# A change to a kernel

A Trainium2 kernel in Tile. Each change is traced through the code before it is run; then its result is given, and at the end why.

## The inputs

From the reference program:

~~~python
D_MODEL = 1024
BATCH = 1
SEQ = 512
DEPTH = 1
DEC_BATCH = 1
DEC_SEQ = 2048
PAST_LEN = 128
N_HEADS = 8
QK_NOPE = 64
QK_ROPE = 32
V_DIM = 64
Q_RANK = 256
KV_RANK = 128
ATTN_W = N_HEADS * V_DIM
Q_BLOCK = 128
ROPE_THETA = 10000.0
SSM_W = D_MODEL // 2
SSM_GROUP = 16
SSM_GROUPS = SSM_W // SSM_GROUP
SSM_STATE = 64
N_DIR = 2
DT_MIN = 1e-3
DT_MAX = 1e-1
IN_W = Q_RANK + KV_RANK + QK_ROPE + SSM_W
MIX_W = ATTN_W + SSM_W
D_FF = 4 * D_MODEL
EPS = 1e-6
kernel_name = "hymba_s5_mla_encoder"
_first_inputs = setup_inputs
_narrow_inputs = setup_inputs
~~~

The reference program's inputs, by name, type and shape:

~~~text
x_prompt: float32 [1, 512, 1024]
x_sample: float32 [1, 2048, 1024]
norm1_g: float32 [1, 1024]
w_in: float32 [1, 1024, 928]
q_norm_g: float32 [1, 256]
w_uq: float32 [1, 256, 768]
kv_norm_g: float32 [1, 128]
w_ukv: float32 [1, 128, 1024]
lam_re: float32 [1, 2, 32, 64]
lam_im: float32 [1, 2, 32, 64]
log_dt: float32 [1, 2, 32]
b_re: float32 [1, 2, 32, 64, 16]
b_im: float32 [1, 2, 32, 64, 16]
c_re: float32 [1, 2, 32, 16, 64]
c_im: float32 [1, 2, 32, 16, 64]
d_skip: float32 [1, 512]
w_glu: float32 [1, 512, 512]
b_glu: float32 [1, 512]
attn_out_g: float32 [1, 512]
ssm_out_g: float32 [1, 512]
w_out: float32 [1, 1024, 1024]
norm2_g: float32 [1, 1024]
w_mlp1: float32 [1, 1024, 4096]
w_mlp2: float32 [1, 4096, 1024]
final_g: float32 [1024]
~~~

## The kernel

This version passes the check below. Parts that the changes do not touch are left out, as marked.

~~~python
from contextlib import ExitStack
import numpy as np
import concourse.bass as bass
import concourse.tile as tile
from concourse import mybir
F32 = mybir.dt.float32
F32R = mybir.dt.float32r
AF = mybir.ActivationFunctionType
ALU = mybir.AluOpType
AX = mybir.AxisListType
PSUM = bass.MemoryType.PSUM
D = 1024
TP, TS = 512, 2048
T = TP + TS
NB = T // 512
# ... lines 16 to 18 left out
SCALE = 1.0 / float(np.sqrt(96.0))
NJ = 322
FF = 4096
NG = 2
# ... lines 23 to 25 left out
WAIT = 14
DVE_SUM = (2, 4)
POOL_X = ()
GLU_AT = 20
GLU_LAG = 0.0
QB = 1
SPARE = True
PT = 2
MX = 3
HB = 10
SSM_COST = 6.5
V_AT = 6
UR = 3
QR = 2
E_STT = False
N2, N3 = 10, 6
K_AT = 2
S0, S1 = 5, 30
S0F = 9
# ... lines 45 to 64 left out
NW, NW2 = 4, 4
LP = 100
N2A = 2
QKV = [("k", 0), ("q", 4), ("v", 0), ("q", 5), ("k", 1), ("v", 1), ("q", 0), ("k", 2), ("v", 2), ("q", 1),
       ("k", 3), ("v", 3), ("q", 2), ("q", 3)]
UH = 10
QO = 2
QP = 3
CX = 4
CB = 1
A1_COST = 5.2
DEC_SB = True
SPY = 1
MANUAL = (ENG.PE, ENG.Activation, ENG.DVE, ENG.Pool, ENG.SP)
def order(n):
    return np.arange(n).reshape(n // 8, 8).T.reshape(-1)
def result(gen):
    while True:
# ... lines 83 to 86 left out
def paced(state):
    while state:
# ... lines 89 to 96 left out
class Later:
# ... lines 98 to 101 left out
    def add(self, n, f):
        while len(self.due) < n:
            self.due.append([])
        self.due[n - 1].append(f)
    def step(self):
        for f in self.due.pop(0) if self.due else ():
            f()
class Weights:
# ... lines 110 to 112 left out
        self.raw, self.tiles = {}, {}
        self.n = [0, 0, 0]
        self.clock = self.used = 0
    def load(self, upto):
        while self.n[0] < min(upto, len(self.srcs)):
# ... lines 118 to 121 left out
    def cast(self, upto):
        while self.n[1] < min(upto, len(self.srcs)):
# ... lines 124 to 127 left out
            self.build.hi(wh, self.raw[i])
            self.tiles[i] = (wh, wl)
            self.n[1] += 1
    def rest(self, upto):
        while self.n[2] < min(upto, len(self.srcs)):
# ... lines 133 to 135 left out
            self.build.lo(wl, self.raw.pop(i), wh, self.srcs[i][1])
            self.n[2] += 1
    def tick(self):
        c = self.clock
        if c % 1 == 0:
            self.rest(int(c) + self.LO)
# ... lines 142 to 145 left out
    def take(self):
        self.rest(self.used + 1)
        self.used += 1
        return self.tiles.pop(self.used - 1)
class Build:
# ... lines 151 to 153 left out
    def dma(self, out, in_):
        self.nc.sync.dma_start(out=out, in_=in_)
    def hi(self, out, in_, **kw):
        self.nc.scalar.activation(out, in_, AF.Copy, **kw)
    def lo(self, out, in_, hi, eng=None):
        (eng or self.nc.vector).tensor_tensor(out, in_, hi.bitcast(F32), ALU.subtract)
    def mm3(self, ps, wh, wl, xh, xl, start=True, stop=True):
        mm = self.nc.tensor.matmul
        mm(ps, wh, xh, start=start, stop=False)
        mm(ps, wh, xl, start=False, stop=False)
        mm(ps, wl, xh, start=False, stop=stop)
    def pool(self, es, side, name, bufs, psum=False):
        kw = {"space": PSUM} if psum else {}
        return es.enter_context(self.tc.tile_pool(name=name, bufs=bufs, side=side, **kw))
# ... lines 168 to 181 left out
    def columns(self, sq, dim, ps_pool, sp, ptag, keep=None, by=None):
# ... lines 183 to 187 left out
        c = sp.tile([128, n], F32, tag="stcol", name="stcol") if keep is None else keep
# ... lines 189 to 206 left out
    def rstd(self, sq, dim, ps_pool, sp, ptag, keep=None, by=None):
        c = yield from self.columns(sq, dim, ps_pool, sp, ptag, keep, by)
        for _ in range(RS):
            yield
        return self.spread(c, ps_pool, ptag)
    def load_w(self, pool, raw_pool, name, nk, cols, step, gains=None, between=None):
        wh = pool.tile([128, nk, cols], F32R, name=name + "h")
        wl = pool.tile([128, nk, cols], F32R, name=name + "l")
        for k in range(0, nk, step):
            raw = raw_pool.tile([128, step, cols], F32, tag="wraw", name="wraw")
            self.dma(raw, self.i[name][:, k:k + step])
            if between is not None:
                between(k)
            if gains is None:
                self.hi(wh[:, k:k + step], raw)
                self.lo(wl[:, k:k + step], raw, wh[:, k:k + step])
                continue
            for j in range(step):
                g = gains[:, k + j:k + j + 1]
                self.hi(wh[:, k + j], raw[:, j], scale=g)
                self.nc.vector.scalar_tensor_tensor(wl[:, k + j], raw[:, j], g, wh[:, k + j].bitcast(F32),
                                                    ALU.mult, ALU.subtract)
        return wh, wl
    def ssum(self, x, n, sp, tag):
        nc = self.nc
        w = x.shape[-1]
        sq = sp.tile([128, n, w], F32, tag=tag, name=tag)
# ... lines 234 to 236 left out
        while m > 1:
# ... lines 238 to 240 left out
    def project_u(self, es):
        nc = self.nc
        S = "right"
        wp = self.pool(es, S, "uw", 1)
        rp = self.pool(es, S, "ur", UR)
# ... lines 246 to 248 left out
        sp = self.pool(es, S, "us", 1)
        pm = self.pool(es, S, "up", 6, True)
        pst = self.pool(es, S, "uq", 1, True)
        xh, xl = [], []
        def split_x(k):
            h_ = xp.tile([128, 512], F32R, tag="xh", name="xh")
            l_ = xp.tile([128, 512], F32R, tag="xl", name="xl")
            self.hi(h_, x[:, k])
            self.lo(l_, x[:, k], h_)
# ... lines 258 to 263 left out
        wh, wl = self.load_w(wp, rp, "w_u", 8, 512, 1, self.g1, first_x)
        yield 0.0
        for b in range(NB):
# ... lines 267 to 273 left out
            acc = sp.tile([128, 512], F32, tag="acc", name="acc", bufs=2)
            add = nc.vector if b in DVE_SUM else nc.gpsimd
            for k in range(8):
                sq = acc if k == 0 else sp.tile([128, 512], F32, tag="sq", name="sq", bufs=4)
# ... lines 278 to 280 left out
            r = result(self.rstd(acc, D, pst, sp, "stat", self.rsc[:, b]))
            rs = sp.tile([128, 512], F32, tag="rs", name="rs", bufs=2)
            nc.scalar.activation(rs, r, AF.Copy)
            self.dma(self.rs1[b:b + 1], rs[0:1])
            for ms in ((0, 1), (2, 3)):
                todo = [(m, pm.tile([128, 512], F32, tag="mm", name="mm")) for m in ms]
                for k in range(8):
                    for m, ps in todo:
                        c = slice(128 * m, 128 * m + 128)
                        self.mm3(ps, wh[:, k, c], wl[:, k, c], xh[k], xl[k], k == 0, k == 7)
# ... lines 291 to 302 left out
    def project_qkv(self, es):
        nc = self.nc
        S = "right"
        wp = self.pool(es, S, "qw", 1)
        sp = self.pool(es, S, "qs", 1)
        op = self.pool(es, S, "qo", QO)
        pm = self.pool(es, S, "qp", 3, True)
        rp = self.pool(es, S, "qr", QR)
        with ExitStack() as es_c:
            cp = self.pool(es_c, S, "cw", 1)
            xr = self.pool(es_c, S, "cx", CX)
            xp = self.pool(es_c, S, "ch", HB)
            wh, wl = self.load_w(cp, rp, "w_c", 8, 448, 1, self.g1)
            kvh, kvl = self.load_w(wp, rp, "w_ukv", 1, 1024, 1)
            uqh, uql = self.load_w(wp, rp, "w_uq", 2, 768, 1)
            c, xs, normed = {}, {}, [-1]
            def load_x(n):
                if n < 2 * NB:
                    xs[n] = []
                    for k in range(0, 8, 2):
                        x = xr.tile([128, 2, 256], F32, tag="x", name="x")
                        self.dma(x, self.i["xT"][:, k:k + 2, 256 * n:256 * n + 256])
                        xs[n] += [x[:, 0], x[:, 1]]
            def latents(b):
                later = Later()
                rs = cp.tile([128, 512], F32, tag="rs", name="rs")
                self.dma(rs, self.rs1[b:b + 1].to_broadcast([128, 512]))
                for n in (2 * b, 2 * b + 1):
                    t0 = 256 * (n % 2)
                    x, xh, xl = xs.pop(n), [], []
                    for k in range(8):
                        h_ = xp.tile([128, 256], F32R, tag="xh", name="xh")
                        l_ = xp.tile([128, 256], F32R, tag="xl", name="xl")
                        self.hi(h_, x[k])
                        later.add(1, lambda k=k, h_=h_, l_=l_: self.lo(l_, x[k], h_))
                        xh.append(h_)
                        xl.append(l_)
                        later.step()
                        yield 0.4
                    later.step()
                    load_x(n + 1)
                    for m in (2, 0, 1, 3):
                        mm = 64 if m == 3 else 128
                        ps = pm.tile([128, 512], F32, tag="mm", name="mm")[0:mm, 0:256]
                        w_ = slice(128 * m, 128 * m + mm)
                        for k in range(8):
                            self.mm3(ps, wh[:, k, w_], wl[:, k, w_], xh[k], xl[k], k == 0, k == 7)
                            if k % 2:
                                later.step()
                                yield 0.65
                        if n == 2 * b:
                            while m < 3 and normed[0] < b - 1:
                                yield 0.65
                            if m == 2:
                                c[b] = [None] * 4
                            c[b][m] = sp.tile([128, 512], F32, tag=f"c{m}", name=f"c{m}", bufs=2 if m == 3 else 1)
                        def out(m=m, mm=mm, ps=ps, t0=t0):
                            d = c[b][m][0:mm, t0:t0 + 256]
                            if m < 3:
                                self.hi(d, ps)
                            else:
                                nc.vector.tensor_tensor(d, ps, rs[0:mm, t0:t0 + 256], ALU.mult)
                        later.add(2, out)
                while later:
                    later.step()
                    yield 0.4
            load_x(0)
            yield 1.0
            yield from latents(0)
            for b in range(NB - 1):
                part = self.qkv(b, c, normed, sp, op, pm, (kvh, kvl, uqh, uql))
                yield from paced([[0.0, 0, part, None], [0.0, 1, latents(b + 1), None]])
        yield from self.qkv(NB - 1, c, normed, sp, op, pm, (kvh, kvl, uqh, uql))
    def qkv(self, b, c, normed, sp, op, pm, weights):
        nc = self.nc
        V, S, GP = nc.vector, nc.scalar, nc.gpsimd
        kvh, kvl, uqh, uql = weights
        cols = lambda m: slice(m * 128, (m + 1) * 128)
        later = Later()
        c = c.pop(b)
        def step(cost):
            later.step()
            return cost
        tok = slice(b * 512, (b + 1) * 512)
        cq_t = sp.tile([128, 512], F32, tag="cos", name="cos")
        sn_t = sp.tile([128, 512], F32, tag="sin", name="sin")
        sk_t = sp.tile([64, 512], F32, tag="sik", name="sik")
        self.dma(cq_t, self.i["cosT"][:, tok])
        self.dma(sn_t, self.i["sinT"][:, tok])
        self.dma(sk_t[32:64], self.i["sinK"][:, tok])
        tmp = lambda n: sp.tile([128, 512], F32, tag=f"r{n}", name=f"r{n}")
        sq = [tmp(n) for n in range(3)]
        for k in (2, 0, 1):
            S.activation(sq[k], c[k], AF.Square)
            yield 0.5
        GP.tensor_tensor(sq[0], sq[0], sq[1], ALU.add)
        split = {}
        for n, (ks, gains, dim) in enumerate((((2,), self.gkv, 128), ((0, 1), self.gq, 256))):
            r = self.rstd(sq[ks[0]], dim, pm, sp, "mm", None, self.rsc[:, b])
            while True:
                try:
                    next(r)
                except StopIteration as e:
                    r = e.value
                    break
                yield 0.8
            for j, k in enumerate(ks):
                ch = sp.tile([128, 512], F32R, tag=f"ch{k}", name=f"ch{k}")
                cl = sp.tile([128, 512], F32R, tag=f"cl{k}", name=f"cl{k}")
                V.scalar_tensor_tensor(c[k], c[k], gains[:, j:j + 1], r, ALU.mult, ALU.mult)
                split[k] = ch, cl
                later.add(1, lambda ch=ch, k=k: self.hi(ch, c[k]))
                later.add(2, lambda cl=cl, ch=ch, k=k: self.lo(cl, c[k], ch))
                yield step(0.8)
        for _ in range(3):
            yield step(0.6)
        normed[0] = b
        (ckh, ckl), cq = split[2], [split[0], split[1]]
        turn = [0]
        def put(ps, shape, parts, view, store):
            turn[0] += 1
            via = turn[0] % PT == 0
            t = {}
            def first():
                t["o"] = o = op.tile(shape, F32R, tag="qk", name="qk")
                t["hl"] = h_, l_ = parts(o)
                t["x"] = ps
                if via:
                    t["x"] = op.tile([128, 512], F32, tag="ev", name="ev")
                    S.activation(t["x"], ps, AF.Copy)
                self.hi(h_, view(t["x"]))
            def second():
                self.lo(t["hl"][1], view(t["x"]), t["hl"][0], GP if via else V)
            later.add(EV, first)
            later.add(EV + 1, second)
            later.add(EV + 3, lambda: store(t["o"].bitcast(F32)))
        def put_rows(ps, store):
            put(ps, [128, 2, 512], lambda o: (o[:, 0], o[:, 1]), lambda x: x, store)
        kr = c[3]
        t1, t2 = tmp(0)[0:32], tmp(1)[0:32]
        ko = op.tile([32, 2, 512], F32R, tag="ro", name="kro", bufs=1)
        V.tensor_tensor(t1, kr[0:32], cq_t[0:32], ALU.mult)
        V.tensor_tensor(t2, kr[32:64], sk_t[32:64], ALU.mult)
        V.tensor_tensor(t1, t1, t2, ALU.add)
        later.add(1, lambda: self.hi(ko[:, 0], t1))
        later.add(2, lambda: self.lo(ko[:, 1], t1, ko[:, 0]))
        later.add(4, lambda: self.dma(self.Kr[b], ko.bitcast(F32)))
        yield step(1.2)
        rp_ = []
        for kind, m in QKV:
            ps = pm.tile([128, 512], F32, tag="mm", name="mm")
            if kind == "k":
                self.mm3(ps, kvh[:, 0, cols(m)], kvl[:, 0, cols(m)], ckh, ckl)
                put_rows(ps, lambda o, m=m: self.dma(self.Ks[b][2 * m:2 * m + 2], o))
            elif kind == "v":
                tt = slice(m * 128, (m + 1) * 128)
                self.mm3(ps, ckh[:, tt], ckl[:, tt], kvh[:, 0, 512:], kvl[:, 0, 512:])
                put(ps, [128, 4, 4, 64], lambda o: (o[:, :, 1:3], o[:, :, 0:4:3]),
                    lambda x: x.rearrange("p (a e d) -> p a e d", a=4, e=2),
                    lambda o, m=m: self.dma(self.Vs[b][m], o.rearrange("p a (e s) d -> p (a e) (s d)", e=2)))
            else:
                for k in range(2):
                    self.mm3(ps, uqh[:, k, cols(m)], uql[:, k, cols(m)], *cq[k], k == 0, k == 1)
                if m < 4:
                    put_rows(ps, lambda o, m=m: self.dma(self.Qn[b][2 * m:2 * m + 2], o))
                else:
                    c_, s_ = tmp(2 * m - 8), tmp(2 * m - 7)
                    later.add(EV, lambda c_=c_, ps=ps: V.tensor_tensor(c_, ps, cq_t, ALU.mult))
                    later.add(EV, lambda s_=s_, ps=ps: V.tensor_tensor(s_, ps, sn_t, ALU.mult))
                    rp_.append((c_, s_))
                    if m == 5:
# ... lines 474 to 476 left out
                        def rope(r_, x):
                            o = op.tile([128, 2, 512], F32R, tag="ro", name="qr", bufs=1)
                            self.hi(o[:, 0], x)
                            later.add(2, lambda: self.lo(o[:, 1], x, o[:, 0], GP))
# ... lines 481 to 483 left out
            yield step(1.1)
            yield step(1.1)
        while later:
            yield step(0.8)
# ... lines 488 to 496 left out
    def ssm_prep(self, kp, tp):
        nc = self.nc
        V, S = nc.vector, nc.scalar
        def t32(name, pool=tp, n=32):
            return pool.tile([128, n], F32, name=name)
# ... lines 502 to 509 stand in the diff
        V.tensor_tensor(zi, lim, dt, ALU.mult)
        S.activation(er, zr, AF.Exp)
        q, r = t32("q"), t32("r")
        V.tensor_scalar(q, zi, float(1 / (2 * np.pi)), 12582912.0, ALU.mult, ALU.add)
        V.tensor_scalar(q, q, 12582912.0, None, ALU.subtract)
        c1 = 6.28125
        c2 = float(np.float32(np.round((2 * np.pi - c1) * 2 ** 21) / 2 ** 21))
        c3 = float(np.float32(2 * np.pi - c1 - c2))
# ... lines 518 to 521 left out
        sn, cs = t32("sn"), t32("cs")
        S.activation(sn, r, AF.Sin)
        S.activation(cs, r, AF.Sin, scale=0.5)
# ... lines 525 to 533 left out
        while w < 8:
            bc = lambda c: P[:, c, :, w:w + 1].to_broadcast([128, 32, w])
            sl = slice(1, w + 1)
            dl = slice(w + 1, 2 * w + 1)
# ... lines 538 to 540 left out
        e8 = tp.tile([128, 2, 32], F32, name="e8")
        ca, sa = cs, sn
        for s in range(3):
            t1 = t32("sqa")
            dst_c, dst_s = (e8[:, 0], e8[:, 1]) if s == 2 else (t32(f"c{s}"), t32(f"s{s}"))
# ... lines 546 to 561 left out
        bc = lambda c: e8[:, c].unsqueeze(2).to_broadcast([128, 32, 8])
# ... lines 563 to 565 left out
        den, am = t32("den"), t32("am")
# ... lines 567 to 585 left out
        for d in range(2):
            ds = slice(64 * d, 64 * d + 64)
            V.tensor_copy(self.Cz[ds, 0, :, d], C[ds, 0])
            V.tensor_scalar(self.Cz[ds, 1, :, d], C[ds, 1], -1.0, None, ALU.mult)
        self.Dc = kp.tile([128, 32], F32, name="Dc")
        self.dma(self.Dc, self.i["Dm"])
        self.mask = kp.tile([128, NJ], F32, name="mask")
        self.dma(self.mask, self.i["mask"])
        self.Es = kp.tile([128, 2, 32, ES], F32, name="Es")
# ... lines 595 to 602 stand in the diff
        while w < 512:
            if w < ES:
                bc = lambda c: st_[:, c].unsqueeze(2).to_broadcast([128, 32, w])
                self.cmul(E[:, 0, :, w:2 * w], E[:, 1, :, w:2 * w], E[:, 0, :, 0:w], E[:, 1, :, 0:w],
                          bc(0), bc(1), (te[:, 0, :, 0:w], te[:, 1, :, 0:w]), (V, nc.gpsimd))
            else:
                n = EW.index(w)
                V.tensor_copy(self.Ek[:, n, 0:2], st_)
                V.tensor_scalar(self.Ek[:, n, 2], st_[:, 1], -1.0, None, ALU.mult)
            t1, nx = t32("sqe"), tp.tile([128, 2, 32], F32, tag="nx", name="nx")
            V.tensor_tensor(t1, st_[:, 1], st_[:, 1], ALU.mult)
            V.tensor_tensor(nx[:, 0], st_[:, 0], st_[:, 0], ALU.mult)
            V.tensor_tensor(nx[:, 0], nx[:, 0], t1, ALU.subtract)
            V.scalar_tensor_tensor(nx[:, 1], st_[:, 0], 2.0, st_[:, 1], ALU.mult, ALU.mult)
            V.tensor_copy(st_, nx)
            w *= 2
            yield
    def ssm(self, es):
        tc, nc = self.tc, self.nc
        V, S, GP, PE = nc.vector, nc.scalar, nc.gpsimd, nc.tensor
        L = "left"
        bp = self.pool(es, L, "sb", 1)
        wp = self.pool(es, L, "sw", 2)
        gp = self.pool(es, L, "sg", 2)
        ps_y = self.pool(es, L, "spy", 1, True)
        Ub = [bp.tile([128, NJ], F32, name=f"U{n}") for n in range(2)]
# ... lines 629 to 631 left out
        def prep(gb):
            gs = slice(NG * gb, NG * gb + NG)
# ... lines 634 to 636 left out
            flat = lambda x: x.rearrange("p c g t h -> p c g (t h)")
# ... lines 638 to 657 left out
            def kernel_rows():
                Mf = flat(t["M"])
                t["kw"] = kw = ps_y.tile([128, NG, 2, 16], F32, tag="y", name="kw")
                for g in range(NG):
                    gg = NG * gb + g
                    z = kw[0:16, g, 1]
                    PE.matmul(kw[:, g], Mf[:, 0, g], self.Cz[:, 0, gg], start=True, stop=False)
                    for c in range(2):
                        PE.matmul(z, Mf[:, c, g, 112:128], self.Cz[:, c, gg, 0], start=False, stop=False)
                    PE.matmul(z, self.ident[:, 0:16], t["dd"][:, g], start=False, stop=False)
                    PE.matmul(kw[:, g], Mf[:, 1, g], self.Cz[:, 1, gg], start=False, stop=True)
# ... lines 669 to 672 left out
            def store():
# ... lines 674 to 677 left out
            def spread():
                t["T"] = wp.tile([128, NG, 128], F32, tag="T", name="T")
# ... lines 680 to 682 left out
            def turn():
                t["tr"] = ps_y.tile([128, 2, NG, 128], F32, tag="y", name="tr")
                for c in range(2):
                    for g in range(NG):
                        PE.transpose(t["tr"][:, c, g], flat(t["M"])[:, c, g], self.ident)
            def turned():
                t["Mt"] = wp.tile([128, 2, NG, 128], F32, tag="Mt", name="Mt")
                self.hi(t["Mt"], t["tr"])
            t["C"] = C = bp.tile([128, 2, NG, 16], F32, tag=f"C{gb % 2}", name="C")
            m = products("M", bp, self.pin, (self.bb[:, 0, gs], self.bb[:, 1, gs]), ALU.subtract, ALU.add)
            o = products("O", wp, self.pout, (C[:, 0], C[:, 1]), ALU.subtract, ALU.add)
            stages = [(-5 + n, f) for n, f in enumerate(m)] + [(1.5, skip)]
            stages += [(4, kernel_rows), (6, rows_out), (8, store), (12, spread), (14, turn), (16, turned)]
            stages += [(2.5 + 1.2 * n, f) for n, f in enumerate(o)]
            return t, sorted(stages, key=lambda s: s[0])
        def group(gg, t):
            g = gg % NG
            m_, g8 = gg // 8, gg % 8
            U = Ub[gg % 2]
            s = {}
            def load():
                src = self.uT[m_][16 * g8:16 * g8 + 16].rearrange("h t j -> t h j")
                self.dma(U[:, 0:64], src[:, :, 0:64])
                self.dma(U[:, 65:321], src[:, :, 64:320])
            def start():
                s["E"] = gp.tile([128, 3, NJ], F32, tag="E", name="E")
                S.activation(s["E"][:, 0:2, 0:ES], self.Es[:, :, gg], AF.Copy)
            def scaled(n):
                w = EW[n]
                k = min(w, NJ - w)
# ... lines 713 to 715 left out
                S.activation(te[:, 1, 0, 0:k], E[:, 1, 0:k], AF.Copy, scale=en)
                S.activation(te[:, 1, 1, 0:k], E[:, 0, 0:k], AF.Copy, scale=ei)
                S.activation(te[:, 0, :, 0:k], E[:, 0:2, 0:k], AF.Copy, scale=er)
            def doubled(n):
                w = EW[n]
                k = min(w, NJ - w)
                GP.tensor_tensor(s["E"][:, 0:2, w:w + k], s["te"][:, 0, :, 0:k], s["te"][:, 1, :, 0:k], ALU.add)
            def rest():
                S.activation(s["E"][:, 2], s["E"][:, 1], AF.Copy, scale=-1.0)
            def decay():
                s["dec"] = gp.tile([128, NJ], F32, tag="dec", name="dec")
                S.activation(s["dec"], self.mask, AF.Copy, scale=self.r8[:, gg:gg + 1])
# ... lines 728 to 734 stand in the diff
                Sv, E, r, x = s["S"][:, :, 0:NJ], s["E"], s["r"], s["x"]
# ... lines 736 to 755 stand in the diff
                V.tensor_tensor(x, Yv, E[:, 0:1].to_broadcast([128, 2, NJ]), ALU.mult)
                V.tensor_tensor(Yv, Yv, E[:, 1:3], ALU.mult)
                V.tensor_tensor(x[:, ::-1], Yv, x[:, ::-1], ALU.add)
            def outer():
                O, x = flat(t["O"]), s["x"]
# ... lines 761 to 767 stand in the diff
            def store():
                self.dma(self.gT[m_][16 * g8:16 * g8 + 16].rearrange("h t j -> t h j"), s["ge"])
            flat = lambda x: x.rearrange("p c g t h -> p c g (t h)")
            stages = [(-8, load), (-10, start)]
# ... lines 772 to 779 stand in the diff
        for _, f in first:
            f()
        yield "u0"
        ps_s = self.pool(es, L, "sps", 1, True)
        events = []
        for gb in range(1, G // NG):
            mats[gb], stages = prep(gb)
            events += [(20 * gb - 10 + s, 1, gb, f) for s, f in stages]
# ... lines 788 to 790 left out
        for s, _, _, f in sorted(events, key=lambda e: e[0]):
            while now + SLOT <= s:
# ... lines 793 to 795 left out
    def load_glu(self, k):
        self.dma(self.w_raw, self.i["w_glu"][:, k])
        self.hi(self.w_glu[0][:, k], self.w_raw)
        self.lo(self.w_glu[1][:, k], self.w_raw, self.w_glu[0][:, k])
    def glu(self, es, wp):
        nc = self.nc
        V, S, GP = nc.vector, nc.scalar, nc.gpsimd
        L = "left"
        gp = self.pool(es, L, "gg", 2)
        op = self.pool(es, L, "go", 1)
        pm = self.pool(es, L, "gps", 2, True)
        pn = self.pool(es, L, "gpn", 1, True)
        wh, wl = self.w_glu
        bg = wp.tile([128, 4], F32, name="bg")
# ... lines 810 to 812 left out
        def load(b):
            g[b] = gp.tile([128, 4, 512], F32, tag="g", name="g")
# ... lines 815 to 820 left out
        def split(b, k):
            if k == 0:
                gh[b] = gp.tile([128, 4, 512], F32R, tag="gh", name="gh")
                gl[b] = gp.tile([128, 4, 512], F32R, tag="gl", name="gl")
            self.hi(gh[b][:, k], g[b][:, k])
            self.lo(gl[b][:, k], g[b][:, k], gh[b][:, k])
        def keep(b, m, t):
            o = op.tile([128, 2, 512], F32R, tag="o", name="o", bufs=2)
            g_ = self.gm[:, 4 + m:5 + m]
            self.hi(o[:, 0], t, scale=g_)
            V.scalar_tensor_tensor(o[:, 1], t, g_, o[:, 0].bitcast(F32), ALU.mult, ALU.subtract)
            self.dma(self.sT[b][:, :, m], o.bitcast(F32))
            if m == 0:
                acc[b] = op.tile([128, 512], F32, tag="acc", name="acc", bufs=2)
                S.activation(acc[b], t, AF.Square, scale=0.5)
                return
            sq = op.tile([128, 512], F32, tag="sq", name="sq", bufs=2)
# ... lines 838 to 843 left out
        for k in range(4):
            split(0, k)
        for b in range(NB):
            for m in range(4):
                c = slice(128 * m, 128 * m + 128)
                ps = pm.tile([128, 512], F32, tag="mm", name="mm")
                for k in range(4):
                    self.mm3(ps, wh[:, k, c], wl[:, k, c], gh[b][:, k], gl[b][:, k], k == 0, k == 3)
                t = op.tile([128, 512], F32, tag="th", name="th", bufs=3)
                S.activation(t, ps, AF.Tanh, scale=0.5, bias=bg[:, m:m + 1])
                V.scalar_tensor_tensor(t, t, 1.0, g[b][:, m], ALU.add, ALU.mult)
                if b + 1 < NB:
                    split(b + 1, m)
# ... lines 857 to 863 left out
            if b + 2 < NB:
                load(b + 2)
        if SB == NB:
            result(self.columns(acc[NB - 1], 512, pn, op, "n", self.rss[:, NB - 1]))
    def attention(self, es):
        tc, nc = self.tc, self.nc
        V, S, GP, PE = nc.vector, nc.scalar, nc.gpsimd, nc.tensor
# ... lines 871 to 887 left out
        def load_q(job, pool=qp):
            q = pool.tile([97, 2, 2, 512], F32R, tag="q", name="q")
            (h, b, _, n), (h2, b2, _, _) = job
            for part, rows in ((self.Qn, slice(0, 64)), (self.Qr, slice(64, 96))):
                src = part[b:b2 + 1, h] if n > 1 else part[b, h:h2 + 1:2]
# ... lines 893 to 906 left out
        def maxpass(job, q):
            mx = ep.tile([128, 8, 4], F32, tag="mx", name="mx", bufs=2)
            nc_ = job[0][3]
            for i in range(8):
                h, _, c0, _ = job[i // 4]
                for c in range(nc_):
# ... lines 913 to 918 left out
                    PE.matmul(ps, q[0:96, i // 4, 0, i % 4 * 128:i % 4 * 128 + 128],
# ... lines 920 to 922 left out
            if nc_ > 1:
                m1 = ep.tile([128, 8], F32, tag="m1", name="m1", bufs=2)
# ... lines 925 to 929 left out
            PE.transpose(ps[0:8, 0:128], m1, self.ident)
            nm = ep.tile([8, 128], F32R, tag="nm", name="nm", bufs=2)
            S.activation(nm, ps[0:8, 0:128], AF.Copy, scale=-1.0)
# ... lines 933 to 942 left out
        def tick(a=None, i=0):
            st["n"] += 1
            n = st["n"]
            if a is not None:
                k, q = Kt[a.e], a.q
                b, ks = a.c0 + i // 4, slice(i % 4 * 128, i % 4 * 128 + 128)
                ps = ps_s.tile([128, 512], F32, tag="s", name="s")
                PE.matmul(ps, k[0:96, b, 1, ks], q[0:96, 0], start=True, stop=False)
                PE.matmul(ps, k[0:96, b, 0, ks], q[0:96, 1], start=False, stop=False)
                PE.matmul(ps, k[0:97, b, 0, ks], q[0:97, 0], start=False, stop=True)
# ... lines 953 to 955 left out
                self.hi(ph, ps)
# ... lines 957 to 960 left out
            for _ in range(2):
                if not ready or ready[0][0] >= n:
                    break
                _, o, j, h_, l_ = ready[0]
# ... lines 965 to 973 left out
                PE.matmul(o.A, v[:, t, o.e:o.e + 2].rearrange("p a d -> p (a d)"), h_,
                          start=(j == 0), stop=(j == o.n - 1))
                PE.matmul(o.B, vb.rearrange("p a d -> p (a d)"), l_, start=(j == 0), stop=False)
# ... lines 977 to 979 left out
            while late:
                o, j, ps_, h_, l_ = late.pop(0)
                self.lo(l_, ps_, h_)
                if j == 0:
                    o.prev = h_
                elif j == 1:
                    o.acc = ep.tile([128, 512], F32, tag="acc", name="acc", bufs=2)
# ... lines 987 to 992 left out
        def finish(a):
            e = a.e
            PE.matmul(a.B, onesel[:, e], a.acc, start=False, stop=True)
            o_ = slice(64 * e, 64 * e + 64)
            x_ = slice(64 * (1 - e), 64 * (1 - e) + 64)
            al = ep.tile([128, 512], F32, tag="al", name="al")
            bt = ep.tile([128, 512], F32, tag="bt", name="bt")
            S.activation(al[o_], a.A[x_], AF.Copy)
            S.activation(bt, a.B, AF.Copy)
# ... lines 1002 to 1008 left out
        def flush():
            while late or ready or st["fin"] is not None:
                result(tick())
                yield 0.6
        def run(job, q, plan, ahead=None):
# ... lines 1014 to 1016 left out
            for s in range(n):
# ... lines 1018 to 1024 left out
                for x in (0.5, 1):
                    next(t, None)
                    for i, (mp, total, s0, s1) in enumerate(plan):
                        while done[i] < total and done[i] * (s1 - s0) < total * (s + x - s0):
# ... lines 1029 to 1043 left out
        for _ in maxpass(jobs[0], qs[0]):
# ... lines 1045 to 1091 left out
    def attention_half(self, b, h, l, pp):
        nc = self.nc
        V, S, GP = nc.vector, nc.scalar, nc.gpsimd
# ... lines 1095 to 1100 left out
        for _ in range(AW if b < 2 else 4):
# ... lines 1102 to 1106 left out
        for _ in range(AW2):
# ... lines 1108 to 1114 left out
        for _ in range(AW3):
            yield
        later = Later()
# ... lines 1118 to 1129 left out
    def split(self, k, x, h, l, acc, scale=1.0):
# ... lines 1131 to 1135 left out
        for _ in range(NWA if b < 2 else NW):
# ... lines 1137 to 1139 left out
        row = (self.mr if tag == "rr" else self.mt).tile([128, 512], F32, tag=tag, name="r")
# ... lines 1141 to 1148 left out
    def mlp_pre(self, b, hx, pp, wo, loaded=None, tail=()):
        V = self.nc.vector
# ... lines 1151 to 1157 left out
        for _ in tail:
# ... lines 1159 to 1162 left out
        wait = WAIT if b < 2 else WAIT2
# ... lines 1164 to 1208 left out
        for _ in range(NW2A if b < 2 else NW2):
# ... lines 1210 to 1214 left out
        later = Later()
# ... lines 1216 to 1224 left out
        while later:
            yield
            later.step()
        self.streams[b] = (h, l, x)
        self.spare = None
    def mlp(self, b, side, last_in=None):
        nc = self.nc
        V, S, GP = nc.vector, nc.scalar, nc.gpsimd
        hs, ls, xa = self.streams[b]
        later = []
        todo = None
        def step():
            nonlocal todo
            for f in later.pop(0) if later else ():
                f()
            self.ws.tick()
            if todo is None:
                todo = side()
            if todo is not None:
                next(todo, None)
        def hidden():
            ps = self.mp.tile([128, 512], F32, tag="p", name="ps")
            for k0 in (0, 4):
                wh, wl = self.ws.take()
                for k in range(4):
                    if k % 2 == 0:
                        step()
                    self.mm3(ps, wh[:, k], wl[:, k], hs[:, k0 + k], ls[:, k0 + k],
                             k0 == 0 and k == 0, k0 == 4 and k == 3)
                    yield 0.64
            t = self.mt.tile([128, 512], F32, tag="t", name="t", bufs=TB)
# ... lines 1256 to 1258 left out
            later.extend([[lambda: S.activation(t, t, AF.Square)], [lambda: self.hi(zh, t)],
                          [lambda: self.lo(zl, t, zh)]])
            return zh, zl
        def project(zs, final, last=None):
            for m0 in (0, 4):
                ws = [self.ws.take() for _ in range(2)]
                n = 4 if m0 == 0 and final is not None and b > 0 else 1
                for m1 in range(0, 4, n):
                    ps = [self.mp.tile([128, 512], F32, tag="p", name="ps") for _ in range(n)]
                    for j, ((wh, wl), (zh, zl)) in enumerate(zip(ws, zs)):
                        for m in range(m1, m1 + n):
                            if (j if n == 1 else m % 2) == 0:
                                step()
                            self.mm3(ps[m - m1], wh[:, m], wl[:, m], zh, zl, j == 0, j == 1)
# ... lines 1273 to 1279 left out
        for f in range(nf):
            z = yield from hidden()
            zs.append(z)
            if f % 2 == 0 and f:
                yield from project(zs[f - 2:f], None)
        while todo is not None and next(todo, todo) is not todo:
            yield 1.28
        acc = self.mt.tile([128, 512], F32, tag="acc", name="acc", bufs=1)
# ... lines 1288 to 1292 left out
        last = Later() if b == NB - 1 else None
        yield from project(zs[nf - 2:nf], acc, last)
        if last is not None:
            last.step()
        self.sq = acc
    def mlp_tail(self, b, pp):
        xa = self.streams[b][2]
        for _ in range((TAIL_WAIT if b else 2) if b + 1 < NB else 1):
            yield
        r = yield from self.rstd(self.sq, D, pp, self.mt, "p")
        yield
        for k in range(8):
            self.nc.vector.scalar_tensor_tensor(xa[:, k], xa[:, k], self.gf[:, k:k + 1], r, ALU.mult, ALU.mult)
            n = 1 if b == NB - 1 else 2
# ... lines 1307 to 1310 left out
        P, V = self.nc.gpsimd, self.nc.vector
# ... lines 1312 to 1321 left out
    def mlps(self):
        self.streams = {}
        with ExitStack() as es, ExitStack() as es_r:
            L = "left"
# ... lines 1326 to 1341 left out
            def sides(b):
                nonlocal hr, wo
                if hr is None:
# ... lines 1345 to 1347 left out
                    wp = self.pool(es_r, "right", "wo", 5)
                    rp = self.pool(es_r, "right", "wor", 5)
                    self.mp = self.pool(es_r, "right", "mpr", 6, True)
                    wo = Weights(self, wp, rp, self.w_list("out") * 3)
                def gen():
                    if b > 1:
                        yield from self.mlp_tail(b - 1, mp)
                        yield from (None for _ in range(40))
                    if b + 1 < NB:
                        yield from self.mlp_pre(b + 1, hr if b % 2 else hl, mp, wo)
                return gen()
            loaded = {0: self.pre_load(0, hl)}
            for b in range(NB):
                if b < 2:
# ... lines 1362 to 1364 left out
                    yield from costed(self.mlp_pre(b, hl, mp, self.ws, loaded[b], tail))
                elif b not in self.streams:
                    yield "attend"
                    yield from costed(sides(b - 1))
                def last_in(b=b):
                    loaded[b + 1] = self.pre_load(b + 1, hl)
                yield from self.mlp(b, lambda b=b: sides(b), last_in if b == 0 else None)
            yield from costed(self.mlp_tail(NB - 1, mp))
    def scratch(self):
# ... lines 1374 to 1376 left out
        self.gT = d([4, 128, 8, NJ], F32, name="gT")
        self.Ks = d([NB, H, 64, 2, 512], F32, name="Ks")
        self.Qn = d([NB, H, 64, 2, 512], F32, name="Qn")
        self.Qr = d([NB, H, 32, 2, 512], F32, name="Qr")
        self.Kr = d([NB, 32, 2, 512], F32, name="Kr")
        self.Vs = d([NB, 4, 128, 8, 128], F32, name="Vs")
        self.Wd = [d([NG, 16, 15, 16], F32, name=f"Wd{g}") for g in range(G // NG)]
        self.rs1 = d([NB, 512], F32, name="rs1")
        self.aT = [d([128, 4, 512], F32, name=f"aT{b}") for b in range(NB)]
        self.sT = [d([128, 2, 4, 512], F32, name=f"sT{b}") for b in range(NB)]
        self.sums = [d([8, 512], F32, name=f"sum{b}") for b in range(NB)]
    def left(self, upto):
        yield PREP_AT
        with ExitStack() as gl:
            with ExitStack() as keep:
                kp = self.pool(keep, "left", "sk", 1)
                with ExitStack() as es:
                    yield from self.ssm_prep(kp, self.pool(es, "left", "st", 1))
                with ExitStack() as es:
                    yield from self.ssm(es)
            wp = self.pool(gl, "left", "gw", 1)
            self.w_glu = [wp.tile([128, 4, 512], F32R, name="w_glu" + c) for c in "hl"]
            self.w_raw = wp.tile([128, 512], F32, name="w_raw")
            yield from self.glu(gl, wp)
        if upto < 4:
            return
        yield from self.mlps()
    def right(self, upto):
        self.rsc = self.rsc_pool.tile([128, NB, 4], F32, name="rsc")
        self.rss = self.rsc_pool.tile([128, SB, 4], F32, name="rss")
        with ExitStack() as es:
            yield from self.project_u(es)
# ... lines 1409 to 1414 left out
        with ExitStack() as es:
            yield from self.attention(es)
# ... lines 1417 to 1429 left out
def drive(state, flags):
    while state:
# ... lines 1432 to 1449 left out
def layouts(inputs):
    f = {k: np.asarray(v) for k, v in inputs.items()}
    A = np.ascontiguousarray
    xs = [f["x_prompt"][0][order(TP)], f["x_sample"][0][order(TS)]]
    x = np.concatenate(xs, 0)
# ... lines 1455 to 1459 left out
    d["w_c"] = A(np.concatenate([w[:, :, 0:384], kr, kr[:, :, 16:32], kr[:, :, 0:16]], 2))
    uq = f["w_uq"][0].reshape(2, 128, 8, 96).transpose(1, 0, 2, 3)
    d["w_uq"] = A(np.concatenate([uq[..., 0:64].reshape(128, 2, 512), uq[..., 64:80].reshape(128, 2, 128),
                                  uq[..., 80:96].reshape(128, 2, 128)], 2))
    kv = f["w_ukv"][0].reshape(1, 128, 8, 128).transpose(1, 0, 2, 3)
    d["w_ukv"] = A(np.concatenate([kv[..., 0:64].reshape(128, 1, 512), kv[..., 64:].reshape(128, 1, 512)], 2))
    col = lambda v: v.reshape(-1, 128).T
    d["gains"] = A(np.concatenate([col(f["norm1_g"][0]), col(f["norm2_g"][0]), col(f["final_g"]),
                                   col(f["attn_out_g"][0]), col(f["ssm_out_g"][0]), col(f["q_norm_g"][0]),
                                   col(f["kv_norm_g"][0]), np.zeros((128, 1), np.float32)], 1))
    pos = np.concatenate([order(TP), order(TS)]).astype(np.float32)
    inv = (np.float32(10000.0) ** (-np.arange(0, 32, 2, dtype=np.float32) / np.float32(32))).astype(np.float32)
    ang = inv[:, None] * pos[None, :]
    cos, sin = np.cos(ang).astype(np.float32), np.sin(ang).astype(np.float32)
    d["cosT"] = A(np.tile(cos, (8, 1)))
    d["sinT"] = A(np.tile(sin, (8, 1)))
    d["sinK"] = A(np.concatenate([-sin, sin], 0))
    d["ident"] = np.eye(128, dtype=np.float32)
# ... lines 1478 to 1492 stand in the diff
    d["w_out"] = A(f["w_out"][0].reshape(8, 128, 8, 128).transpose(2, 1, 0, 3))
    d["w1"] = A(f["w_mlp1"][0].reshape(8, 128, 32, 128).transpose(2, 1, 0, 3))
    d["w2"] = A(f["w_mlp2"][0].reshape(32, 128, 8, 128))
    return d
def finish(yT):
    y = np.asarray(yT).transpose(1, 0, 2).reshape(D, T).T
    outs = []
    for y_, n in ((y[:TP], TP), (y[TP:], TS)):
        o = np.empty((1, n, D), np.float32)
# ... lines 1502 to 1504 left out
def kernel(**inputs):
    import concourse.bacc as bacc
    from concourse.bass_utils import run_bass_kernel_spmd
# ... lines 1508 to 1516 left out
~~~

## The check

Each version is built for the chip and then run in the instruction-level simulator with its race detector on. The run must end, and the outputs must be finite and agree with the reference within bounds. A version can fail by a data race, a semaphore race, a deadlock, NaN or inf, wrong values, a read of memory that it has not written, or a refusal by the build. The simulator fills memory that was never written with NaN and refuses most reads of bytes that still belong to an earlier tile. Tile gives a tile its slot at its first write; tiles of one tag take their slots in the order in which the code first writes them, while other ready work may be reordered; a deadlock over slots is found when the kernel is built.

## Change 1, to the kernel above

~~~diff
--- before.py
+++ after.py
@@ -502,8 +502,6 @@
         par = tp.tile([128, 3, 32], F32, name="par")
         self.dma(par, self.i["par"])
         lre, lim, ldt = par[:, 0], par[:, 1], par[:, 2]
-        sgn = t32("sgn", n=1)
-        self.dma(sgn, self.i["sgn"])
         dt, zr, zi, er = t32("dt"), t32("zr"), t32("zi"), t32("er")
         S.activation(dt, ldt, AF.Exp)
         V.tensor_tensor(zr, lre, dt, ALU.mult)
@@ -595,8 +593,7 @@
         self.Ek = kp.tile([128, len(EW), 3, 32], F32, name="Ek")
         E, te = self.Es, tp.tile([128, 2, 32, 16], F32, name="te")
         st_ = tp.tile([128, 2, 32], F32, name="step")
-        V.tensor_copy(st_[:, 0], e8[:, 0])
-        V.tensor_scalar(st_[:, 1], e8[:, 1], sgn[:, 0:1], None, ALU.mult)
+        V.tensor_copy(st_, e8)
         V.memset(E[:, 0, :, 0], 1.0)
         V.memset(E[:, 1, :, 0], 0.0)
         w = 1
@@ -728,7 +725,8 @@
             def inner():
                 s["S"] = ps_s.tile([128, 2, 512], F32, tag="S", name="S")
                 for c in range(2):
-                    PE.matmul(s["S"][:, c, 0:NJ], t["Mt"][:, c, g], U, start=True, stop=True)
+                    PE.matmul(s["S"][0:64, c, 0:NJ], t["Mt"][:, c, g, 0:64], U, start=True, stop=True)
+                    PE.matmul(s["S"][64:128, c, 0:NJ], t["Mt"][:, c, g, 64:128], U[:, ::-1], start=True, stop=True)
             def rotate():
                 s["r"] = gp.tile([128, 2, NJ], F32, tag="r", name="r", bufs=1)
                 s["x"] = gp.tile([128, 2, NJ], F32, tag="x", name="x")
@@ -736,20 +734,13 @@
                 V.tensor_tensor(r, Sv, E[:, 0:1].to_broadcast([128, 2, NJ]), ALU.mult)
                 V.tensor_tensor(x, Sv, E[:, 2:0:-1], ALU.mult)
                 V.tensor_tensor(r, x[:, ::-1], r, ALU.add)
-            def scan(back):
+            def scan(c):
                 dec = s["dec"]
-                if not back:
+                if c == 0:
                     s["Y"] = gp.tile([128, 2 * NJ + 2], F32, tag="Y", name="Y", bufs=1)
-                    V.memset(s["Y"][:, 1:2 * NJ + 1:2 * NJ - 1], 0.0)
-                rf, Y = s["r"].rearrange("p c j -> p (c j)"), s["Y"]
-                for c in (1, 0) if back else (0, 1):
-                    f_, e_ = slice(c * NJ, c * NJ + NJ), c * NJ + NJ
-                    if back:
-                        b_ = slice(e_ - 1, c * NJ - 1 if c else None, -1)
-                        V.tensor_tensor_scan(Y[64:128, b_], dec[64:128, ::-1], rf[64:128, b_], 0.0, ALU.mult, ALU.add)
-                    else:
-                        V.tensor_tensor_scan(Y[0:64, 2 + c * NJ:2 + e_], dec[0:64], rf[0:64, f_], 0.0,
-                                             ALU.mult, ALU.add)
+                    V.memset(s["Y"][:, 1:2], 0.0)
+                V.tensor_tensor_scan(s["Y"][:, 2 + c * NJ:2 + c * NJ + NJ], dec, s["r"][:, c], 0.0,
+                                     ALU.mult, ALU.add)
             def unrotate():
                 Yv = s["Y"][:, 1:2 * NJ + 1].rearrange("p (c j) -> p c j", c=2)
                 E, x = s["E"], s["x"]
@@ -761,7 +752,8 @@
                 s["y"] = yp = ps_y.tile([128, NJ], F32, tag="y", name="yp")
                 PE.matmul(yp, t["T"][:, g], U, start=True, stop=False)
                 for c in range(2):
-                    PE.matmul(yp, O[:, 1 - c, g], x[:, 1 - c], start=False, stop=c == 1)
+                    PE.matmul(yp, O[0:64, 1 - c, g], x[0:64, 1 - c], start=False, stop=False)
+                    PE.matmul(yp, O[64:128, 1 - c, g], x[64:128, 1 - c, ::-1], start=False, stop=c == 1)
             def gelu():
                 s["ge"] = gp.tile([128, NJ], F32, tag="ge", name="ge")
                 S.activation(s["ge"], s["y"], AF.Gelu_apprx_tanh)
@@ -772,8 +764,8 @@
             step = 9.0 / len(EW)
             for n in range(len(EW)):
                 stages += [(-9.5 + step * n, lambda n=n: scaled(n)), (-9.5 + step * (n + 0.6), lambda n=n: doubled(n))]
-            stages += [(-0.4, rest), (-3.2, decay), (0, inner), (2, rotate), (4.5, lambda: scan(False)),
-                       (5.5, lambda: scan(True)), (6.5, unrotate), (9, outer), (11, gelu), (13, store)]
+            stages += [(-0.4, rest), (-3.2, decay), (0, inner), (2, rotate), (4.5, lambda: scan(0)),
+                       (5.5, lambda: scan(1)), (6.5, unrotate), (9, outer), (11, gelu), (13, store)]
             return stages
         mats = {}
         mats[0], first = prep(0)
@@ -1478,15 +1470,13 @@
     dn = lambda v: v.transpose(0, 2, 1).reshape(128, 32)
     ldt = np.broadcast_to(f["log_dt"][0][:, None, :], (2, 64, 32)).reshape(128, 32)
     d["par"] = A(np.stack([dn(f["lam_re"][0]), dn(f["lam_im"][0]), ldt], 1))
-    d["sgn"] = np.repeat(np.array([[1.0], [-1.0]], np.float32), 64, 0)
     d["Bm"] = A(np.stack([f[k][0].transpose(0, 2, 1, 3).reshape(128, 32, 16) for k in ("b_re", "b_im")], 1))
     d["Cm"] = A(np.stack([f[k][0].transpose(0, 3, 1, 2).reshape(128, 32, 16) for k in ("c_re", "c_im")], 1))
     d["Dm"] = np.zeros((128, 32), np.float32)
     d["Dm"][0:16] = f["d_skip"][0].reshape(32, 16).T
     mask = np.ones((128, NJ), np.float32)
-    mask[:, [64, 321]] = 0.0
-    mask[0:64, [0, 65]] = 0.0
-    mask[64:128, [63, 320]] = 0.0
+    mask[0:64, [64, 321, 0, 65]] = 0.0
+    mask[64:128, [257, 0, 258, 1]] = 0.0
     d["mask"] = mask
     d["w_glu"] = A(f["w_glu"][0].reshape(4, 128, 512).transpose(1, 0, 2))
     d["b_glu"] = A(f["b_glu"][0].reshape(4, 128).T)
~~~

### Trace

1. The hunks, in order.
- a. `ssm_prep`: the tile `sgn` and its DMA are removed.
- b. `st_` becomes a plain copy of `e8`, both [128, 2, 32], with no sign flip on partitions 64:128.
- c. `inner`: one matmul per `c` becomes two, into `S[0:64, c]` and `S[64:128, c]` (PSUM tag "S", two banks). The second streams `U[:, ::-1]`.
- d. `scan(c)`: one forward scan over 128 partitions into `Y` (tag "Y", bufs=1, 646 columns). The memset shrinks from columns 1 and 644 to column 1.
- e. `outer`: each accumulating matmul splits into a K=64 matmul on partitions 0:64 and one on 64:128 with reversed `x`, both into `yp` (PSUM tag "y").
- f. The stages call `scan(0)` and `scan(1)` at the same times as before.
- g. The host drops `d["sgn"]` and sets new `mask` zeros for partitions 64:128.

2. Hunks a, b, g: is `sgn` still read? Its printed readers were the DMA and the `tensor_scalar` into `st_[:, 1]`, and both are removed. The input declarations and lines 546 to 585 are left out. `V.tensor_copy(st_, e8)` has matching shapes. No wait that other work depends on goes with the removed DMA.

3. Hunk c, shapes and banks. `lhsT` is `Mt[:, c, g, 0:64]`, so K=128 and M=64, and the output has 64 partitions by 322 columns. 322 fp32 values are 1288 bytes, inside one 2 KiB bank; c=0 uses the first bank and c=1 the second.
- Does the second `start=True` spoil the first result? The Trainium skill, "PSUM — Partial Sum Buffer", states that the first-matmul flag clears bits, not data, over the bank and only the quadrants written. Output 0:64 covers quadrants 0 and 1, and output 64:128 covers quadrants 2 and 3. Nothing accumulates, so the results are independent.
- Both matmuls span all 128 rows and differ only in column tile, and their output partitions are disjoint. No collision arises here.
- Whether a step of -1 is accepted on the moving operand: the Trainium skill does not say. This stays open.

4. Who writes the bytes read through `U[:, ::-1]`? The reversed view covers the same columns 0..321 as `U`. `load` writes 0:64 and 65:321. Columns 64 and 321 rely on lines 629 to 631, which are left out. The set of bytes read has not grown.

5. Hunk d, coverage of `Y`. `scan(0)` writes columns 2..323, `scan(1)` writes 324..645, and the memset writes column 1. `unrotate` reads `Y[:, 1:645]`, so every column read is written on all 128 partitions. Column 644 lost its memset but now lies inside 324..645. The scan inputs `dec` and `r[:, c]` both start at partition 0. With bufs=1, the memset is the first write and waits for the previous group's `unrotate`, which comes earlier in code order, so there is no slot cycle.

6. Values at the seams, partitions 0:64. `Yv[0][j]` is `Y[1+j]`, which is scan output j-1. `Yv[1][0]` is `Y[323]`, the last output of c=0 at j=321. There the mask is 0 and `U[321]` is the pad, so the value is `r[321]`, zero if the pad is zero. This is the earlier forward behaviour.

7. Values on partitions 64:128. Reversed index j' = 321 - j.
- The pads 321 and 64 map to j' = 0 and 257.
- The long sequence 320..65 maps to j' = 1..256, and the short one 63..0 maps to j' = 258..321.
- The resets belong at 0, 1, 257 and 258, which equals `[257, 0, 258, 1]`.
- `Y[323]` on these partitions is the c=0 output at j'=321. That is the full backward state at j=0, finite and nonzero.
- It becomes `Yv[1][0]` and enters `x[:, :, 0]`. After `::-1` it lands in column 321 of `yp`, the pad column. Likewise j'=257 carries state into column 64, the other pad.
- In the old code, backward `Yv[c][j]` was output j+1, so column 64 already carried the state of column 65. Column 321 held zero. It now holds a finite nonzero value and is stored to `gT`. The reader at lines 815 to 820 is left out, but `load` shows that this column is no token.
- j'=258 reads output 257, which is `r` at the pad, zero. The short sequence starts clean, and j'=1 likewise reads output 0.

8. The rotation sign. The old backward half used E with a conjugated step, indexed by j. A backward recurrence in j is a forward recurrence in j'. With unconjugated E indexed by j', partitions 64:128 run exactly the arithmetic of the forward half, so removing the sign matches the reversal. The mathematics holds.

9. Hunk e, the TensorE sequence into `yp`, one bank, all 128 partitions:
- `T` with K=128, `start=True`;
- c=0: `O[0:64, 1]` with `x[0:64, 1]`, rows 0..63;
- c=0: `O[64:128, 1]` with `x[64:128, 1, ::-1]`, rows 64..127;
- c=1: the same pair for component 0, with `stop` on the last.

The written bits are set by the first matmul over 322 columns on all four quadrants, so the four later ones add. The accumulation flags are sound.

10. Do these neighbours collide? The Trainium skill, "TensorE: Matmul & The Clock Gate", states that the row tile position follows the start partition of the operands, and that matmuls on different row groups run concurrently, starting a few nanoseconds apart. So the 0:64 and 64:128 matmuls are different row tiles in flight together. Program order of start and end does not keep their write streams apart. The Trainium skill, "PSUM — Partial Sum Buffer", states that different row tiles cannot access one bank at the same time, that software must synchronise them, and that such writes of one tiling mode into one bank and quadrant raise the collision error. Both write columns 0..321 of the same bank on all four quadrants. Tile gives two TensorE instructions on one PSUM tile queue order only, and no printed line puts a wait between `PE.matmul(yp, O[0:64, ...` and `PE.matmul(yp, O[64:128, ...`. Three adjacent pairs per group switch row tile, for all 32 groups, starting at gg=0. The old code had only K=128 matmuls here. The suspicion follows through to a PSUM bank conflict.

11. Space: PSUM tags keep their shapes, and SBUF shrinks by `sgn`. The stage order of hunk f is unchanged.

12. Weighing. Coverage, masks and sign close in steps 5 to 8. The reversed moving operand of step 3 could be refused at build, but the printed lines and the skill give no ground for that. The fault that follows from the printed lines is step 10: unsynchronised writes from two row tiles into the single bank of `yp`, met on every schedule at the first `outer`. The forecast is a data race by PSUM bank conflict.

Verdict before the run: it fails with a data race (chance of passing: 14 in 100).

### Result

The version failed with a data race.

~~~text
PsumBankConflict: PSUM bank conflict (core 0): PE WRITE(yp_1846) and the earlier PE WRITE(yp_1846) both use PSUM bank 0, partitions 0-31, and nothing orders them: the earlier instruction is PE instruction #590 and engine PE is only synchronized with PE instructions through #551. PSUM collision: two Tensor Engine matmuls from different row tiles (stationary operands at SBUF partitions 0 and 64, tiling mode 64x128) write the same PSUM bank quadrant (partitions 0-127 and 0-127) without ordering. The PE array runs different row tiles of one tiling mode concurrently; on trn2 this is NRT error 1004 (PSUM_COLLISION) at 4 or more fp32 columns per matmul and silently wrong sums at 1-2 columns.
Prior Instruction I-1848 :  PE Matmult wait:S[DVE_49]>=273 out=[dt.float32@yp_1846_set:[[322, 128], [1, 322]]] in=[dt.float32@x_1706_set+322:[[644, 64], [1, 322]], dt.float32@O_622_set+256:[[512, 64], [1, 128]]] start_tensor_calc=False stop_tensor_calc=False tile_size=(64, 128) tile_position=(0, 0) 
Current Instruction I-1849 :  PE Matmult out=[dt.float32@yp_1846_set:[[322, 128], [1, 322]]] in=[dt.float32@x_1706_set+41859:[[644, 64], [-1, 322]], dt.float32@O_622_set+33024:[[512, 64], [1, 128]]] start_tensor_calc=False stop_tensor_calc=False tile_size=(64, 128) tile_position=(64, 0) 
~~~

## Trying a fix

Step 10 found this fault: the message's I-1848 (PE #590, row tile 0) and I-1849 (row tile 64) are the c=0 pair from `outer` into `yp_1846`, with PE synchronized only through #551. A repair needs K=128 matmuls, so `unrotate` must reverse the upper half of `x`.

~~~diff
--- before.py
+++ after.py
@@ -745,7 +745,9 @@
                 Yv = s["Y"][:, 1:2 * NJ + 1].rearrange("p (c j) -> p c j", c=2)
                 E, x = s["E"], s["x"]
-                V.tensor_tensor(x, Yv, E[:, 0:1].to_broadcast([128, 2, NJ]), ALU.mult)
+                r = s["r"]
+                V.tensor_tensor(r, Yv, E[:, 0:1].to_broadcast([128, 2, NJ]), ALU.mult)
                 V.tensor_tensor(Yv, Yv, E[:, 1:3], ALU.mult)
-                V.tensor_tensor(x[:, ::-1], Yv, x[:, ::-1], ALU.add)
+                V.tensor_tensor(x[0:64, ::-1], Yv[0:64], r[0:64, ::-1], ALU.add)
+                V.tensor_tensor(x[64:128, ::-1, ::-1], Yv[64:128], r[64:128, ::-1], ALU.add)
             def outer():
                 O, x = flat(t["O"]), s["x"]
@@ -753,6 +755,5 @@
                 PE.matmul(yp, t["T"][:, g], U, start=True, stop=False)
                 for c in range(2):
-                    PE.matmul(yp, O[0:64, 1 - c, g], x[0:64, 1 - c], start=False, stop=False)
-                    PE.matmul(yp, O[64:128, 1 - c, g], x[64:128, 1 - c, ::-1], start=False, stop=c == 1)
+                    PE.matmul(yp, O[:, 1 - c, g], x[:, 1 - c], start=False, stop=c == 1)
             def gelu():
                 s["ge"] = gp.tile([128, NJ], F32, tag="ge", name="ge")
~~~

All three matmuls into `yp` now span 128 rows, so no row tiles meet there. The upper half of `x` is stored in token order, and the lower half is unchanged. `r` is free after both scans, and its last use at 6.5 precedes the next group's `rotate`. The reversed output shares no tile with its inputs. No space is added. What remains is a wrong value hidden behind the conflict, which steps 5 to 8 make unlikely. Chance of passing: 88 in 100.

The patched version passed the check.

The run confirms the cure in the simulator, not on a chip: no second row tile writes `yp`, and the values agree. The cause's "A repair needs K=128 matmuls" is too strong, since separate banks or a real ordering would also do. That `r`'s use at 6.5 precedes the next `rotate` guesses at left-out spacing. The patch gives up the split in `outer` and holds `r` until `unrotate`; the reversal of `U` stays.

## Why change 1 failed

The rule stands in the message and in the Trainium skill, "PSUM — Partial Sum Buffer": different row tiles of one tiling mode run concurrently and must not write one bank and quadrant unless software orders them. Before the change these matmuls used all 128 rows, so no second row tile was there and queue order sufficed. A chip would be harmed: by that page, such writes raise error 1004 at four or more fp32 columns (not run on a chip).

The trace in hindsight. The forecast was right, and step 10 decided it. One sentence of step 7 is false: on partitions 64:128 the old code did not hold zero throughout column 321. `Yv[0][321]` is `Y[:, 322]`, where the backward scan of c=1 wrote its state at j=0; only component 1, `Y[:, 644]`, was zero there. The verdict does not rest on it.

The doubt of step 3 is settled for the build and the simulator: the patched version keeps `U[:, ::-1]` as a moving operand and passes. It also keeps the split `inner`, the scan body, the mask and the unsigned step, so its pass bears out the conclusions of steps 3, 5, 6 and 8, and of step 7 on the resets and the clean starts. Step 2 rested on left-out lines for other readers of `sgn`, step 4 for columns 64 and 321 of `U`, step 6 on the pad being zero, and step 7 on the unseen reader of `gT`; the pass agrees with these readings without showing the lines.

To carry over. When matmuls belong to different row tiles of one tiling mode, as the two 64-row pieces of a K=128 matmul split along the contraction do when their operands start at different partitions, check whether they write the same PSUM bank and quadrant: queue order under Tile does not separate those writes, so something else must order them. A split by output partitions, as in `inner`, gives column tiles on disjoint quadrants, which may share a bank.
